# A change to a kernel

A Trainium2 kernel in raw Bass. Each change is traced through the code before it is run; then its result is given, and at the end why.

## The inputs

From the reference program:

~~~python
D_MODEL = 1024
BATCH = 1
SEQ = 128
DEPTH = 2
DEC_BATCH = 1
DEC_SEQ = 512
PAST_LEN = 256
GRID_W = 64
MIX_WIDTH = D_MODEL
ATT_WIDTH = MIX_WIDTH // 2
CONV_WIDTH = MIX_WIDTH - ATT_WIDTH
N_ATT_HEADS = 4
V_HEAD_DIM = ATT_WIDTH // N_ATT_HEADS
QK_HEAD_DIM = V_HEAD_DIM // 2
N_CONV_GROUPS = 8
CONV_K = 3
ROPE_BASE = 10000.0
D_FF = 2816
N_EXPERTS = 8
TOP_K = 2
D_FF_EXPERT = 1408
N_DENSE = (DEPTH + 1) // 2
N_MOE = DEPTH // 2
N_MOD = 6
Q_BLOCK = 128
NORM_EPS = 1e-6
IN_COLS = 3 * ATT_WIDTH + 3 * CONV_WIDTH
kernel_name = 'hybrid_diffattn_shortconv_prefix_dit_step'
_drawn_inputs = setup_inputs
def setup_inputs(seed: int = 0) -> dict:
    key = jax.random.key(seed)
    ks = jax.random.split(key, 21)
    f32 = jnp.float32
    def nrm(k, shape, s):
        return jax.random.normal(k, shape, f32) * s
    return {
        'x_prompt': nrm(ks[0], (BATCH, SEQ, D_MODEL), 1.0),
        'x_sample': nrm(ks[1], (DEC_BATCH, DEC_SEQ, D_MODEL), 1.0),
        'cache_k': nrm(ks[2], (DEC_BATCH, DEPTH, PAST_LEN, N_ATT_HEADS, 2, QK_HEAD_DIM), 1.0),
        'cache_v': nrm(ks[3], (DEC_BATCH, DEPTH, PAST_LEN, N_ATT_HEADS, V_HEAD_DIM), 1.0),
        'c': nrm(ks[4], (DEC_BATCH, D_MODEL), 1.0),
        'c_ctx': nrm(ks[5], (D_MODEL,), 1.0),
        'w_ada': nrm(ks[6], (DEPTH, D_MODEL, N_MOD * D_MODEL), 0.5 * D_MODEL ** -0.5),
        'b_ada': nrm(ks[7], (DEPTH, N_MOD * D_MODEL), 0.01),
        'norm_mix_g': 1.0 + nrm(ks[8], (DEPTH, D_MODEL), 0.02),
        'norm_ffn_g': 1.0 + nrm(ks[9], (DEPTH, D_MODEL), 0.02),
        'w_in': nrm(ks[10], (DEPTH, D_MODEL, IN_COLS), D_MODEL ** -0.5),
        'lambda_qk': nrm(ks[11], (DEPTH, 4, QK_HEAD_DIM), 0.1),
        'subln_g': 1.0 + nrm(ks[12], (DEPTH, V_HEAD_DIM), 0.02),
        'conv_w': nrm(ks[13], (DEPTH, CONV_K, CONV_WIDTH), CONV_K ** -0.5),
        'w_out': nrm(ks[14], (DEPTH, MIX_WIDTH, D_MODEL), MIX_WIDTH ** -0.5),
        'w_gu_dense': nrm(ks[15], (N_DENSE, D_MODEL, 2 * D_FF), D_MODEL ** -0.5),
        'w_down_dense': nrm(ks[16], (N_DENSE, D_FF, D_MODEL), D_FF ** -0.5),
        'w_router': nrm(ks[17], (N_MOE, D_MODEL, N_EXPERTS), D_MODEL ** -0.5),
        'w_gu_moe': nrm(ks[18], (N_MOE, N_EXPERTS, D_MODEL, 2 * D_FF_EXPERT), D_MODEL ** -0.5),
        'w_down_moe': nrm(ks[19], (N_MOE, N_EXPERTS, D_FF_EXPERT, D_MODEL), D_FF_EXPERT ** -0.5),
        'final_g': 1.0 + nrm(ks[20], (D_MODEL,), 0.02),
    }
def setup_inputs(seed=0):
    import zlib
    import numpy as np
    out = dict(_drawn_inputs(seed))
    spreads = {}
    factors = {'norm_mix_g': 2.804,
     'norm_ffn_g': 3.576,
     'subln_g': 24.885,
     'final_g': 8.812,
     'cache_k': 8.0,
     'cache_v': 8.0}
    for name, (base, spread) in spreads.items():
        noise = np.random.default_rng([zlib.crc32(name.encode()), seed]).standard_normal(out[name].shape)
        drawn = base * np.exp(spread * noise) if base else spread * noise
        out[name] = __import__('jax').numpy.asarray(drawn.astype(out[name].dtype))
    for name, factor in factors.items():
        out[name] = (out[name] * factor).astype(out[name].dtype)
    return out
~~~

## The kernel

This version passes the check below. Parts that the changes do not touch are left out, as marked.

~~~python
from contextlib import ExitStack
import concourse.bass as bass
from concourse import mybir
P = 128
D = 1024
KB = D // P
CTX, LAT, PAST = 128, 512, 256
T = CTX + LAT
HALF = T // 2
TA = T + 4
TT = T // P
NKEY = LAT + PAST
# ... lines 13 to 15 left out
HEADS, QK, VH = 4, 64, 128
CONV_BLOCKS = 4
# ... lines 18 to 40 left out
SEGMENTS = [(0, slice(0, CTX), slice(0, CTX), 0), (0, slice(CTX, HALF), slice(CTX, HALF), 1),
            (1, slice(0, HALF), slice(HALF, T), 1)]
TOKENS_OF = [(slice(0, CTX), 0), (slice(CTX, T), 1)]
# ... lines 44 to 116 left out
def mingle(items, groups, counts, allowed, quads={}):
    steps = [(g, k) for g in groups for k in range(KB)]
    at, done = {items.index(item): [row] for item, row in quads.items()}, 0
    for i, count in enumerate(counts):
# ... lines 121 to 129 left out
    for i, item in enumerate(items):
# ... lines 131 to 143 left out
for _c, (_kind, _j) in enumerate(IN_KINDS):
# ... lines 145 to 165 left out
            count += 1
        out.append(at[key])
    return out, count
IN_ITEMS = {l: numbered(IN_SEQ[l]) for l in range(LAYERS)}
DENSE_ITEMS = numbered(DENSE)
DENSE_BLOCKS = blocks_of(DENSE)
PAD, ROT = {}, {}
def plan():
    at, n, q, g = {}, 0, 0, 0
    for l in range(LAYERS):
        items, chunks = IN_ITEMS[l]
        steps = [("ada", 0, len(ADA_FIRST), 5)] if l == 0 else []
        steps += [("norm1", 0, l, l), ("in", chunks, len(items), len(items)),
                 ("sub", 0, HEADS, None), ("out", OUT_CH, OUT_CH, OUT_CH), ("norm2", 0, 1, 1)]
        if l % 2 == 0:
            steps += [("ffn", DENSE_ITEMS[1], len(DENSE), DENSE_BLOCKS[1])]
        else:
            steps += [("route", 0, 3 + TT, 3 + TT),
                      ("ffn", MAIN_N, MAIN_Q, MAIN_G)]
        for name, dn, dq, dg in steps:
            if dg is None:
                ROT[l], PAD[l] = g % 4, 1
                dg = 1
            at[l, name] = (n, q, g)
            n, q, g = n + dn, q + dq, g + dg
    return at
AT = plan()
NORM_AT = [(0, ADA_FIRST.index(("norm", 0, 0)), ADA_BLOCK["norm", 0]), AT[0, "norm2"], AT[1, "norm1"],
           AT[1, "norm2"]]
SPREAD_AT = [ADA_FIRST.index(("spread", 0, 0))]
ROWS_AT = [AT[0, "ada"][1] + ADA_FIRST.index(("rows", 0, 0))] + [
# ... lines 197 to 204 stand in the diff
def hybrid_step(nc, xT, condT, ada_w, in_w, out_w, gu_w, down_w, router_w, b_ada, g_mix, g_ffn, g_fin, lam_qk,
                subln, conv_w, kcT, vc, cos, sin, ident, iota, below, moe_down_w, y, newk, newv):
    with ExitStack() as ctx:
        def sb(name, shape, dt=F32, c=ctx):
            return c.enter_context(nc.sbuf_tensor(name, shape, dt))
        def sem(name):
            return ctx.enter_context(nc.semaphore(name))
        x = sb("x", [P, KB, T])
        with ExitStack() as ops:
            a_hi = sb("a_hi", [P, KB, TA], F32R, c=ops)
            a_lo = sb("a_lo", [P, KB, T], F32R, c=ops)
        yab = sb("yab", [P, 2, TT, D])
        yab_end = sb("yab_end", [P, KB * (TA - T)])
        ht = yab[:, 0]
        hraw = yab[:, 1].rearrange("p a b -> p (a b)").rearrange("p (k t) -> p k t", k=KB)
        raw = sb("raw", [P, RAW, CHUNK])
        w_hi = sb("w_hi", [P, SPLIT, CHUNK], F32R)
        w_lo = sb("w_lo", [P, SPLIT, CHUNK], F32R)
        with ExitStack() as cat_h:
            cc_hi = sb("cc_hi", [P, CONV_BLOCKS, T], F32R, c=cat_h)
        st = sb("st", [P, 2, T])
        tt = sb("tt", [P, 2, T])
        sq = sb("sq", [P, 2, T])
        ss = sb("ss", [P, T])
        diag = sb("diag", [P, TT, P])
        rms = sb("rms", [P, HEADS, TT])
        eps = sb("eps", [P, 1])
        cos_s = sb("cos_s", [P, LAT])
        sin_s = sb("sin_s", [P, LAT])
        ones = sb("ones", [P, P])
        idn = sb("idn", [P, P])
# ... lines 236 to 260 left out
        convw = sb("convw", [P, LAYERS, 3, CONV_BLOCKS])
        nbias = sb("nbias", [P, 4])
        rsum = sb("rsum", [P, HEADS, TT, 2])
        rinv = sb("rinv", [P, 2])
        cmix = sb("cmix", [P, 2])
        ssq = sb("ssq", [P, HEADS, TT])
        reps = sb("reps", [P, HEADS, TT])
# ... lines 268 to 285 left out
        room = sb("room", [P, EXPERTS])
# ... lines 287 to 294 left out
        with ExitStack() as mix:
            with ExitStack() as cat_a:
                ca_hi = sb("ca_hi", [P, HEADS, T], F32R, c=cat_a)
                ca_lo = sb("ca_lo", [P, HEADS, T], F32R, c=cat_a)
            kT = sb("kT", [P, HEADS, KCOLS], c=mix)
            qT = sb("qT", [P, HEADS, T], c=mix)
            vtok = sb("vtok", [P, KT, HEADS * VH], c=mix)
            with ExitStack() as vs:
                vT = sb("vT", [P, HEADS, T], c=vs)
            pr = sb("pr", [P, 2, 2, NKEY], c=mix)
            with ExitStack() as cat_c:
                cc_lo = sb("cc_lo", [P, CONV_BLOCKS, T], F32R, c=cat_c)
            gcx = sb("gcx", [P, CONV_BLOCKS, T], c=mix)
            pT = sb("pT", [P, 2, NKEY], c=mix)
            ada_raw = sb("ada_raw", [P, QUAD, D], c=mix)
        ada_acc = ada_raw[:, 2:4, :]
        att = ada_raw[:].rearrange("p a b -> p (a b)")[:, 0:HEADS * T].rearrange("p (h t) -> p h t", h=HEADS)
        lq = pr[:].rearrange("p a b c -> p (a b c)")[:, HEADS * T:].rearrange("p (l c) -> p l c", l=LAYERS)
# ... lines 313 to 333 left out
            before = sb("before", [P, TT + 1, EXPERTS], c=moe)
# ... lines 335 to 359 left out
        def cat_operand(k):
            return (ca_hi[:, k, :], ca_lo[:, k, :]) if k < HEADS else (cc_hi[:, k - HEADS, :], cc_lo[:, k - HEADS, :])
# ... lines 362 to 364 left out
        def turned_weights(l):
            return ps[:, (ROT[l] + 3) % 4].rearrange("p b c -> p (b c)")[:, 0:NKEY]
        def outputs(l):
            return ps[:, (ROT[l] + 3) % 4, 1, NKEY - 512:512].rearrange("p (a b) -> p a b", a=2)
# ... lines 369 to 407 left out
        ahi_done = sem("ahi_done")
# ... lines 409 to 413 left out
        conv_ready = sem("conv_ready")
# ... lines 415 to 428 left out
        att_ready = sem("att_ready")
# ... lines 430 to 505 left out
        operand = {}
        for l in range(LAYERS):
            for what, k in (("h1", KB), ("cat", KB), ("h2", KB), ("act", 2 * FB if l % 2 == 0 else 0)):
                if l % 2 and what == "h2":
                    k = 0
                operand[l, what] = count
                count += k
        @block.sync
        def _(sp):
# ... lines 515 to 540 left out
            for l in range(LAYERS):
                w = 0
                for item, c in IN_ITEMS[l][0]:
# ... lines 544 to 546 left out
                    if c == RAW:
# ... lines 548 to 550 left out
                        else:
                            sp.wait_ge(pv_done, l * NS)
# ... lines 553 to 561 left out
                sp.dma_start(newk[l], kT[:, :, 0:CTX]).then_inc(k_out, 16)
                sp.wait_ge(vt_ready, 4 * (l + 1))
                sp.dma_start(newv[l], vT[:, :, 0:CTX]).then_inc(v_out, 16)
# ... lines 565 to 573 left out
                if l % 2 == 0:
                    sp.wait_ge(alo_done, operand[l, "cat"] + KB)
# ... lines 576 to 580 left out
                else:
# ... lines 582 to 586 left out
                    def store_tokens(shared=()):
                        for t in range(TT):
                            for hf in range(2):
                                four, toks = slice(4 * hf, 4 * hf + 4), slice(t * P, (t + 1) * P)
                                if t in shared and hf == 1:
                                    sp.wait_ge(yblk_act, shared.index(t) + 1)
# ... lines 593 to 606 left out
                    sp.wait_ge(alo_done, operand[l, "cat"] + KB)
# ... lines 608 to 615 left out
                    for t in (0, 1, 3, 4, 2):
                        if t in ROWS_BY_POOL:
                            sp.wait_ge(ht_pool, ROWS_BY_POOL.index(t) + 1)
                        else:
                            sp.wait_ge(ht_dve, ROWS_BY_DVE.index(t) + 1)
# ... lines 621 to 649 left out
        def _(pe):
# ... lines 651 to 663 left out
            def project_out(l, opnd):
                n0, q0, g0 = AT[l, "out"]
                order = [4, 5, 6, 7, 0, 1, 2, 3]
                for c in range(2, OUT_CH):
                    pe.wait_ge(lo_done, n0 + c + 1)
                    open_block(g0 + c)
                    for j, k in enumerate(order):
# ... lines 671 to 749 left out
            for l in range(LAYERS):
                if l == 0:
                    n0, q0, g0 = AT[l, "ada"]
                    pe.wait_ge(cs_ready, 1)
                    for kind, grp, q in ADA_FIRST:
                        spread_done = (kind, grp, q) in ADA_FIRST[ADA_FIRST.index(("spread", 0, 0)) + 1:]
# ... lines 756 to 773 left out
                def scores(*ms):
                    todo = []
                    for m in ms:
                        if m >= 2 * NS:
                            continue
                        if m >= 3:
                            pe.wait_ge(exp_done, 2 * l * NS + m - 2)
                        nk = STEPS[m // 2][3]
                        todo += [(c0, m, min(nk, c0 + 512), min(nk, c0 + 512) == nk) for c0 in range(0, nk, 512)]
                    for c0, m, c1, last in sorted(todo):
                        h, t, k0, nk = STEPS[m // 2]
# ... lines 785 to 791 left out
                two_blocks([(n0, g0), (n0 + 1, g0 + 1)], operand[l, "h1"], 2 * l if l else None)
                for b, (item, c) in enumerate(IN_ITEMS[l][0]):
# ... lines 794 to 832 left out
                def weigh_values(i):
                    h, t, k0, nk = STEPS[i]
                    pe.wait_ge(pt_ready, l * NS + i + 1)
# ... lines 836 to 846 left out
                def first_chunks(cs_, j0, j1):
                    for j in range(j0, j1):
                        k = order[j]
                        pe.wait_ge(alo_done, operand[l, "cat"] + j + 1)
# ... lines 851 to 855 left out
                for i, (h, t, k0, nk) in enumerate(STEPS):
# ... lines 857 to 859 left out
                    if i == NS - 1:
                        pe.wait_ge(exp_done, 2 * (l + 1) * NS - 2)
                        pe.wait_ge(lo_done, on0 + 1)
                        first_chunks([0], 0, HEADS)
                    pe.wait_ge(comb_done, l * NS + i + 1)
                    if i > 0:
                        pe.wait_ge(pt_ready, l * NS + i)
                    if i > 1:
                        pe.wait_ge(att_ready, l * NS + i - 1)
# ... lines 869 to 875 left out
                pe.wait_ge(att_ready, l * NS + NS - 1)
                weigh_values(NS - 1)
                pe.wait_ge(exp_done, 2 * (l + 1) * NS)
                pe.wait_ge(lo_done, on0 + 2)
                first_chunks([1], 0, HEADS)
                for h in range(HEADS):
                    pe.wait_ge(att_norm, HEADS * l + h + 1)
                    if h >= 2:
                        pe.wait_ge(alo_done, operand[l, "cat"] + HEADS + h - 1)
# ... lines 885 to 888 left out
                    if h:
                        first_chunks([0, 1], HEADS + h - 1, HEADS + h)
                first_chunks([0, 1], KB - 1, KB)
                project_out(l, operand[l, "cat"])
                n0, q0, g0 = AT[l, "ffn"]
                if l % 2 == 0:
                    two_blocks([(n0, g0), (n0 + 1, g0 + 1)], operand[l, "h2"], 2 * l + 1)
                    for i, (item, c) in enumerate(DENSE_ITEMS[0]):
# ... lines 897 to 914 left out
                        for pos, k in pieces:
                            if down and b == 2 * FB:
                                pe.wait_ge(alo_done, operand[l, "act"] + half * FB + k + 1)
# ... lines 918 to 921 left out
                else:
# ... lines 923 to 1028 left out
                    def scatter_on(g, t, hf, hi_count):
                        for part, ready in ((ey_hi, ahi_done), (ey_lo, alo_done)):
# ... lines 1031 to 1037 left out
                    def turn_tokens(g, pooled=(), warm_up=0):
                        for t in range(TT):
# ... lines 1040 to 1042 left out
                            if t in pooled:
                                pe.wait_ge(pool_scaled, pooled.index(t) + 1)
# ... lines 1045 to 1055 left out
                    def main_expert(part):
                        oo = operand[l, "act"]
# ... lines 1058 to 1112 left out
                    def expert(u, it, now):
                        nn, qq, gg = mn + u * UNIT_CH, mq + u * len(EXPERT), mg + u * EXPERT_BLOCKS
                        oo = operand[l, "act"] + u * EXPERT_OPERANDS
# ... lines 1116 to 1157 left out
                    with pe.If(pe.value_load(most_i[0:1, 0:1], min_val=0, max_val=EXPERTS) < 1):
                        main_expert(MAIN[len(START):])
                        lg = g0 + MAIN_G
                        last_lo = operand[l, "act"] + LO_BASE[-1]
# ... lines 1162 to 1177 left out
                    with pe.Else():
# ... lines 1179 to 1181 left out
                        pe.wait_ge(alo_done, operand[l, "act"] + GENERAL * EXPERT_OPERANDS)
# ... lines 1183 to 1190 left out
        def _(act):
            def split_hi(n, q, it=0, pern=0, perq=0):
# ... lines 1193 to 1196 left out
                nc.scalar.activation(w_hi[:, s, :], raw[:, n % RAW, :], ACT.Copy).then_inc(hi_done, 1)
# ... lines 1198 to 1211 left out
            def keep_rstd():
                act.wait_ge(mm_done, SPREAD_AT[0] + 1)
                nc.scalar.activation(rstd, ps[:, NORM_AT[0][2] % 4, :, 0:HALF], ACT.Copy).then_inc(rstd_ready, 1)
# ... lines 1215 to 1219 left out
            def gained(i, kb):
                l, which = i // 2, i % 2
                if kb == 0:
                    act.wait_ge(mod_ready, i + 1)
                    nc.scalar.activation(a_hi[:, :, T:T + 2], mods[:, l, 3 * which * KB:(3 * which + 1) * KB, :], ACT.Copy)
                if i:
                    act.wait_ge(x_new, KB * (i - 1) + kb + 1)
                for toks, c in TOKENS_OF:
                    ins = nc.scalar.activation(a_hi[:, kb, toks], x[:, kb, toks], ACT.Copy,
                                               scale=gains[:, l, which, kb, c:c + 1])
                ins.then_inc(ahi_done, 1)
            def gained_raw(kb):
# ... lines 1232 to 1234 left out
                for toks, c in TOKENS_OF:
                    ins = nc.scalar.activation(hraw[:, kb, toks], x[:, kb, toks], ACT.Copy,
# ... lines 1237 to 1242 left out
            def take_rows(grp, g0):
                nc.scalar.activation(mrow, ps[:, (g0 + ADA_BLOCK["rows", grp]) % 4, 0, 0:QCOLS], ACT.Copy)\
# ... lines 1245 to 1248 left out
            for l in range(LAYERS):
                if l == 0:
# ... lines 1251 to 1258 left out
                    act.wait_ge(mm_done, q0 + ADA_FIRST.index(("turn", 0, 0)) + 1)
# ... lines 1260 to 1268 left out
                for b, (item, c) in enumerate(IN_ITEMS[l][0]):
# ... lines 1270 to 1272 left out
                    if kind in ("k", "q", "v", "gc"):
                        buf = {"k": kT, "q": qT, "v": vT, "gc": gcx}[kind]
                        act.wait_ge(in_scaled, IN_CH * l + c + 1)
                        biased(buf[:, j, 0:T], ACT.Identity, c % 8, QK ** -0.5 if kind == "q" else 1.0)\
                            .then_inc({"k": kq_raw, "q": kq_raw, "v": vt_ready, "gc": gcx_ready}[kind], 1)
                if l == 0:
                    act.wait_ge(tok_set, 1)
                    nc.scalar.activation(tok[:, :, 0], tokf[:], ACT.Copy).then_inc(tok_hi, 1)
                act.wait_ge(lam_sum, LAYERS)
                nc.scalar.activation(lexp[:, l, :], lsum[:, l, :], ACT.Exp).then_inc(lam_exp, 1)
                act.wait_ge(v_out, 16 * (l + 1))
                act.wait_ge(mm_done, q0 + IN_SEQ[l].index(("turn", 3)) + 1)
                def exponentials(m):
                    i, s = m // 2, m % 2
                    nk = STEPS[i][3]
                    act.wait_ge(max_done, 2 * l * NS + m + 1)
                    if i >= 2:
                        act.wait_ge(tr_done, l * NS + i - 1)
                    nc.scalar.activation(pr[:, i % 2, s, 0:nk], score_rows(l, m)[:, 0:nk], ACT.Exp,
                                         bias=nbias[:, m % 4:m % 4 + 1],
                                         accum_out=rsum[:, STEPS[i][0], STEPS[i][1], s:s + 1])\
                        .then_inc(exp_done, 1)
                def take_tail(i):
                    nk = STEPS[i][3]
                    if i >= 2:
                        act.wait_ge(pv_done, l * NS + i - 1)
                    if nk > 512:
                        act.wait_ge(tr_tail, TAILS * l + tails(i))
                        nc.scalar.activation(pT[:, i % 2, 512:nk], turned_weights(l)[:, 512:nk], ACT.Copy).then_inc(pt_tail, 1)
                def take_transposed(i):
                    nk = STEPS[i][3]
                    act.wait_ge(tr_done, l * NS + i + 1)
# ... lines 1305 to 1311 stand in the diff
                for i in range(NS):
                    exponentials(2 * i)
                    if i >= 1:
                        take_tail(i - 1)
# ... lines 1316 to 1327 stand in the diff
                square_head(HEADS - 1)
                act.wait_ge(att_ms, l + 1)
                nc.scalar.activation(rms[:], ssq[:], ACT.Sqrt, scale=1.0 / VH).then_inc(att_root, 1)
                n0, q0, g0 = AT[l, "sub"]
                for h in range(HEADS):
                    act.wait_ge(mm_done, q0 + h + 1)
                    if h == 0:
                        act.wait_ge(k_out, 16 * (l + 1))
                    flat = ps[:, (ROT[l] + (3, 0)[h % 2]) % 4].rearrange("p b c -> p (b c)")
                    nc.scalar.activation(ca_hi[:, h, :], flat[:, 0:T], ACT.Copy, scale=subgs[:, l:l + 1])\
                        .then_inc(ahi_done, 1)
                n0, q0, g0 = AT[l, "out"]
                for c in range(OUT_CH):
                    if l == 0 or c < OUT_CH - 2:
                        split_hi(n0 + c + 2, q0 + c)
                    square(2 * l + 1, c)
                    if l == 0:
                        gained(1, c)
                    else:
                        gained_raw(c)
                if l == 0:
                    keep_root(1)
                else:
                    root(3, D)
                n0, q0, g0 = AT[l, "ffn"]
                if l % 2 == 0:
                    for i, (item, c) in enumerate(DENSE_ITEMS[0]):
                        if c is not None:
                            split_hi(n0 + c + 2, q0 + i)
                        if item[0] == "ada":
                            continue
# ... lines 1359 to 1370 left out
                        else:
                            act.wait_ge(t_done, ff + 1)
                            nc.scalar.activation(act_hi[:, f, :], tt[:, f % 2, :], ACT.Copy).then_inc(ahi_done, 1)
                else:
                    rn, rq, rg = AT[l, "route"]
                    act.wait_ge(mm_done, rq + 1)
                    nc.scalar.activation(lgT[:, T:T + 2], ps[:, rg % 4, 1, HALF:HALF + 2], ACT.Copy)
                    nc.scalar.activation(lgT[:, 0:T].rearrange("p (a b) -> p a b", a=2), ps[:, rg % 4, :, 0:HALF],
                                         ACT.Copy).then_inc(lgT_ready, 1)
                    act.wait_ge(rms_ready, 1)
                    for b, t in ((3, 1), (4, 2)):
                        act.wait_ge(mm_done, rq + b + 1)
                        nc.scalar.activation(ht[:, t, :].rearrange("p (a b) -> p a b", a=2), ps[:, (rg + b) % 4], ACT.Copy,
# ... lines 1384 to 1387 left out
                    nc.scalar.activation(grouped[:, :, :, 0], gates[:], ACT.Copy).then_inc(gates_hi, 1)
                    def slots_of(slot, u, i):
                        rows = slice(0, ROWS[i])
                        nc.scalar.activation(selT[rows, u, i, 0:512], ps[rows, slot, 0, :], ACT.Copy)
                        nc.scalar.activation(selT[rows, u, i, 512:T], ps[rows, slot, 1, 0:T - 512], ACT.Copy)
                        nc.scalar.activation(gsl[rows, u, i, :], ps[rows, slot, 1, 256:258], ACT.Copy)\
                            .then_inc(selT_ready, 1)
                    def gathered(slot, i, rows_, size):
                        nc.scalar.activation(
                            rows_[:, 4 * i:4 * i + 4, 0, :].rearrange("p (a k) c -> p a k c", a=2),
                            ps[:, slot, :, 0:2 * size].rearrange("p a (k c) -> p a k c", k=2), ACT.Copy)\
                            .then_inc(ahi_done, 1)
                    def last_outputs_hi():
                        for hf in range(2):
                            for st_ in range(ST):
                                rows, cols = slice(0, ROWS[st_]), slice(512 * hf, 512 * (hf + 1))
                                act.wait_ge(ey_scaled, ST * hf + st_ + 1)
                                nc.scalar.activation(ey_hi[rows, st_, cols], ey[rows, st_, cols], ACT.Copy)\
                                    .then_inc(ahi_done, 1)
                    def scale_rows(t, src):
                        act.wait_ge(rinv_ready, t + 1)
                        nc.scalar.activation(yab[:, 0, t, :].rearrange("p (a b) -> p a b", a=2), src, ACT.Copy,
                                             scale=trms[:, t:t + 1]).then_inc(rows_scaled, 1)
                    def token_roots(seeded=(), pooled=()):
# ... lines 1412 to 1415 left out
                        for t in range(TT):
                            if t >= 2 and t - 2 not in pooled:
                                scale_rows(t - 2, source(t - 2))
                            if t in seeded:
                                act.wait_ge(mm_done, q0 + MAIN_Q + LAST_ORDER.index((t, 1)) + 1)
# ... lines 1421 to 1430 left out
                    def outputs_hi(g, u):
                        for st_ in range(ST):
                            rows = slice(0, ROWS[st_])
                            nc.scalar.activation(ey_hi[rows, st_, :].rearrange("p (a b) -> p a b", a=2),
                                                 ps[rows, (g + st_) % 4], ACT.Copy,
                                                 scale=gslot[rows, u, st_:st_ + 1]).then_inc(ahi_done, 1)
                    def main_expert(part):
                        before_q = 0
                        for kind, e, i, q, g, c in part:
# ... lines 1440 to 1454 left out
                            elif kind == "comb":
# ... lines 1456 to 1458 left out
                                nc.scalar.activation(yab[:, 0, i, :], yab[:, 0, i, :], ACT.Copy, scale=g1[:, i:i + 1])\
                                    .then_inc(weighed, 1)
                            elif kind == "gu" and i % 2 == 0:
                                act.wait_ge(mm_done, q0 + q + 1)
                                act.wait_ge(t_done, FC0 + done - 2)
                                nc.scalar.activation(st[:, f % 2, 0:some], ps[:, slot, 0, some:2 * some], ACT.Copy)\
                                    .then_inc(gate_part, 1)
                            elif kind == "xt":
# ... lines 1467 to 1470 left out
                                nc.scalar.activation(x_tok[:, i, :].rearrange("p (a b) -> p a b", a=2), ps[:, slot],
                                                     ACT.Copy).then_inc(xt_done, 1)
                                if i == TT - 1 and part is MAIN:
                                    split_hi(n0, q0)
                            elif kind == "gu":
# ... lines 1476 to 1478 left out
                                if f:
                                    nc.scalar.activation(ea[:, f - 1, 0:some], tt[:, (f - 1) % 2, 0:some], ACT.Copy)\
                                        .then_inc(ahi_done, 1)
                                act.wait_ge(mm_done, q0 + q + 1)
                                nc.scalar.activation(tt[:, f % 2, CAP:CAP + some], ps[:, slot, 0, some:2 * some], ACT.Copy)\
                                    .then_inc(up_part, 1)
                                if f == FB - 1:
                                    act.wait_ge(t_done, FC0 + done)
                                    nc.scalar.activation(ea[:, f, 0:some], tt[:, f % 2, 0:some], ACT.Copy)\
                                        .then_inc(ahi_done, 1)
                                    if e == LAST_E:
                                        nc.scalar.activation(warm[:], eps[:], ACT.Sqrt)
                            elif kind == "down" and i == FB - 1:
                                if e < LAST_E:
# ... lines 1493 to 1495 left out
                                    nc.scalar.activation(ey[:, 0, :].rearrange("p (a b) -> p a b", a=2), ps[:, slot],
                                                         ACT.Copy).then_inc(ey_ready, 1)
                                else:
# ... lines 1499 to 1501 left out
                                    nc.scalar.activation(ey[0:some, 1, :].rearrange("p (a b) -> p a b", a=2),
                                                         ps[BASE:BASE + some, (g0 + g + 1) % 4], ACT.Copy)\
# ... lines 1504 to 1506 left out
                    def expert(u, it, now):
# ... lines 1508 to 1510 left out
                        for j, (kind, i, b, c) in enumerate(EXPERT):
# ... lines 1512 to 1520 left out
                            elif kind == "gu" and i % 2 == 0:
# ... lines 1522 to 1524 left out
                                nc.scalar.activation(st[:, f % 2, 0:CAP], ps[:, slot, 0, CAP:2 * CAP], ACT.Copy)\
                                    .then_inc(gate_part, 1)
                            elif kind == "gu":
# ... lines 1528 to 1531 left out
                                if f:
                                    nc.scalar.activation(ea[:, f - 1, 0:CAP], tt[:, (f - 1) % 2, 0:CAP], ACT.Copy)\
                                        .then_inc(ahi_done, 1)
                                act.wait_ge(mm_done, qq + j + 1 + perq * now)
                                nc.scalar.activation(tt[:, f % 2, CAP:2 * CAP], ps[:, slot, 0, CAP:2 * CAP], ACT.Copy)\
                                    .then_inc(up_part, 1)
                                if f == FB - 1:
                                    act.wait_ge(t_done, ff + f + 1 + 2 * FB * now)
                                    nc.scalar.activation(ea[:, f, 0:CAP], tt[:, f % 2, 0:CAP], ACT.Copy).then_inc(ahi_done, 1)
# ... lines 1541 to 1549 left out
                    with act.If(act.value_load(most_i[0:1, 0:1], min_val=0, max_val=EXPERTS) < 1):
                        main_expert(MAIN)
                        token_roots(SEEDED, POOLED)
                        for t in SHARED:
                            act.wait_ge(mm_done, q0 + MAIN_Q + 2 * TT + t + 1)
                            for kb in range(4, KB):
                                ins = nc.scalar.activation(x[:, kb, t * P:(t + 1) * P],
                                                           ps[:, (g0 + MAIN_G + TT + t) % 4, 1, (kb - 4) * P:(kb - 3) * P],
                                                           ACT.Copy, scale=gfin[:, kb:kb + 1])
                            ins.then_inc(yblk_act, 1)
                    with act.Else():
# ... lines 1561 to 1563 left out
                        for t in range(TT):
                            act.wait_ge(hst_in[t % 2], 16 * (t // 2 + 1))
                            nc.scalar.activation(ht_hi[:, t, :], hst[:, t % 2, :], ACT.Copy).then_inc(hst_hi, 1)
# ... lines 1567 to 1573 left out
        def _(pool):
# ... lines 1575 to 1650 left out
            def load_modulation(groups):
                for grp in groups:
                    for k in range(KB):
                        m = KB * (grp - 3) + k
                        if grp == groups[0] and k < 2:
                            if grp == 3:
                                pool.wait_ge(mm_done, ROWS_AT[2] + 1)
                            else:
                                pool.wait_ge(alo_done, operand[0, "cat"] + KB)
# ... lines 1660 to 1680 left out
            for i, t in enumerate(ROWS_BY_POOL):
# ... lines 1682 to 1692 left out
        def _(dve):
            chain = [0]
            def link(ins):
                chain[0] += 1
                ins.then_inc(dve_step, 1)
                dve.wait_ge(dve_step, chain[0])
# ... lines 1699 to 1703 left out
            def lo_part(dst, full, hi, done):
                dve.wait_ge(ahi_done, done)
                nc.vector.tensor_tensor(dst, full, hi.bitcast(F32), ALU.subtract).then_inc(alo_done, 1)
# ... lines 1707 to 1719 left out
            def gained_lo(i, kb, opnd):
                l, which = i // 2, i % 2
                dve.wait_ge(ahi_done, opnd + kb + 1)
# ... lines 1723 to 1749 left out
            def residual(l, g, gate, d, x_sem=None):
                for n, (hf, cols, toks, c) in enumerate(SEGMENTS):
# ... lines 1752 to 1782 left out
                    link(nc.vector.tensor_tensor(mrow, mrow, ps[:, g % 4, 0, 0:QCOLS], ALU.add))
                dve.wait_ge(blk_free, g)
                dve.sem_inc(blk_free, 1)
                if grp > 2 or q_ == 1:
                    dve.sem_inc(row_done, 1)
            def weigh_modulation(item):
                for grp, k in WEIGHED[item]:
                    m = KB * (grp - 3) + k
                    dve.wait_ge(ada_in[m % 2], 16 * (m // 2 + 1))
                    if m:
                        dve.wait_ge(ada_done, m)
                    if k == 0 and grp > 3:
                        dve.wait_ge(mm_done, ROWS_AT[grp - 1] + 1)
                    for c in range(2):
                        part, share = ada_raw[:, m % 2, :], cs[:, k, c:c + 1]
                        if k == 0:
                            ins = nc.vector.tensor_scalar(ada_acc[:, c, :], part, share, None, ALU.mult)
                        else:
                            ins = nc.vector.scalar_tensor_tensor(ada_acc[:, c, :], part, share, ada_acc[:, c, :],
                                                                 op0=ALU.mult, op1=ALU.add)
                    ins.then_inc(ada_done, 1)
            def lambda_sums(l):
                link(nc.vector.tensor_tensor(lp[:, 0:QK], lq[:, l, 0:QK], lq[:, l, QK:2 * QK], ALU.mult))
                link(nc.vector.tensor_tensor(lp[:, QK:], lq[:, l, 2 * QK:3 * QK], lq[:, l, 3 * QK:], ALU.mult))
                nc.vector.tensor_reduce(lsum[:, l, :], lp[:].rearrange("p (a b) -> p a b", a=2), AX, ALU.add)\
                    .then_inc(lam_sum, 1)
                link(nc.vector.tensor_scalar(subgs[:, l:l + 1], subg[:, l:l + 1], 1.0 - LAM_INIT[l], None,
                                             ALU.mult))
            def token_numbers():
                link(nc.vector.tensor_tensor(lp[:], iot[:, 0:P], idn[:], ALU.mult))
                link(nc.vector.tensor_reduce(pcol[:], lp[:], AX, ALU.add))
                link(nc.vector.tensor_scalar(tokf[:], iot[:, 0:TT], float(P), pcol[:, 0:1], ALU.mult, ALU.add))
                nc.vector.tensor_copy(tok_u[:], tokf[:]).then_inc(tok_set, 1)
                link(nc.vector.tensor_scalar(room[:], iot[:, 0:EXPERTS], -8.0, 200.0, ALU.mult, ALU.add))
                link(nc.vector.tensor_scalar(room[:], room[:], 100.0, None, ALU.min))
                link(nc.vector.memset(room[:, 0:1], float(CAP)))
            nc.vector.memset(cs[:], 0.0).then_inc(cs_clear, 1)
            for i in range(3):
                nc.vector.memset(pick[:, i:i + 1], float(i == 1))
            dve.wait_ge(consts_in, 16 * 3)
            nc.vector.tensor_copy(fold[:].rearrange("p (j z) -> p j z", z=2),
                                  idn[:].rearrange("p (j r) -> p j r", r=32)[:, :, 0:2]).then_inc(fold_ready, 1)
            nc.vector.tensor_reduce(four_sum[:], idn[:].rearrange("p (j r) -> p r j", r=32)[:, 0:EXPERTS, :], AX, ALU.add)\
                .then_inc(four_ready, 1)
            for l in range(LAYERS):
                if l == 0:
                    n0, q0, g0 = AT[l, "ada"]
                    reciprocal_root(0)
                    dve.wait_ge(row_done, 1)
                    dve.sem_inc(blk_free, 1)
                    modulation(l, 0, g0 + ADA_BLOCK["turn", 0], q0 + ADA_FIRST.index(("turn", 0, 0)))
                    dve.wait_ge(row_done, 2)
                    dve.sem_inc(blk_free, 1)
                    modulation(0, 1, AT[0, "ada"][2] + ADA_BLOCK["turn", 1],
                               AT[0, "ada"][1] + ADA_FIRST.index(("turn", 1, 0)), 1)
                    split_lo(0)
                    for kb in range(KB):
                        gained_lo(0, kb, operand[0, "h1"])
                        if kb == 0:
                            split_lo(1)
                else:
                    gained_lo(2, KB - 1, operand[l, "h1"])
                n0, q0, g0 = AT[l, "in"]
                lat = slice(CTX, T)
                swp, cv = tt[:, 1, 0:LAT], tt[:, 0, :]
                def row_max(m):
                    if m >= 2 * NS:
                        return
                    dve.wait_ge(scores_done if m % 2 else scores_even, l * NS + m // 2 + 1)
                    nc.vector.tensor_reduce(nbias[:, m % 4:m % 4 + 1], score_rows(l, m)[:, 0:STEPS[m // 2][3]], AX, ALU.max,
# ... lines 1853 to 1857 left out
                def combine(i):
                    h, t, k0, nk = STEPS[i]
                    b = i % 2
                    dve.wait_ge(exp_done, 2 * (l * NS + i + 1))
# ... lines 1862 to 1867 left out
                for b, (item, c) in enumerate(IN_ITEMS[l][0]):
# ... lines 1869 to 1905 left out
                    elif kind in ("v", "gc"):
                        if kind == "v" and j == 0 and l:
                            dve.wait_ge(tr_done, l * NS)
                        dve.wait_ge(mm_done, q0 + b + 1)
                        scaled((vT if kind == "v" else gcx)[:, j, :], slot, c % 8).then_inc(in_scaled, 1)
# ... lines 1911 to 1917 left out
                    elif kind == "xin":
# ... lines 1919 to 1923 left out
                        link(with_bias(gcx[:, j, :], tt[:, 1, :], c % 8, gcx[:, j, :]))
                    else:
                        last = j == CONV_BLOCKS - 1
# ... lines 1927 to 1929 left out
                        link(nc.vector.tensor_scalar(cv, gcx[:, j, :], convw[:, l, 1, j:j + 1], None, ALU.mult))
                        for lo, hi in ((0, CTX), (CTX, T)):
                            link(nc.vector.scalar_tensor_tensor(cv[:, lo + 1:hi], gcx[:, j, lo:hi - 1],
                                                                convw[:, l, 0, j:j + 1], cv[:, lo + 1:hi],
                                                                op0=ALU.mult, op1=ALU.add))
                            link(nc.vector.scalar_tensor_tensor(cv[:, lo:hi - 1], gcx[:, j, lo + 1:hi],
                                                                convw[:, l, 2, j:j + 1], cv[:, lo:hi - 1],
                                                                op0=ALU.mult, op1=ALU.add))
                        if last:
                            row_max(2)
                            lambda_of_layer()
                            combine(0)
                        dve.wait_ge(mm_done, q0 + b + 1)
                        scaled(tt[:, 1, :], slot, c % 8).then_inc(in_scaled, 1)
                        dve.wait_ge(in_scaled, done)
                        dve.sem_inc(blk_free, 1)
                        if last:
                            row_max(3)
                            row_max(4)
                        if last:
                            combine(1)
                            row_max(5)
                            row_max(6)
                        link(with_bias(gcx[:, j, :], tt[:, 1, :], c % 8, cv))
                        dve.sem_inc(conv_ready, 1)
                def take_output(i):
                    h, t, _, _ = STEPS[i]
                    dve.wait_ge(pv_done, l * NS + i + 1)
                    nc.vector.tensor_copy(att[:, h, t * P:(t + 1) * P], outputs(l)[:, i % 2, :]).then_inc(att_ready, 1)
                def sum_head(h):
                    dve.wait_ge(att_sq, HEADS * l + h + 1)
                    nc.vector.tensor_reduce(ssq[:, h, :], sq[:, h % 2, :].rearrange("p (t c) -> p t c", c=VH), AX, ALU.add)\
                        .then_inc(att_sum, 1)
                for i in range(NS):
                    if i >= 2:
                        combine(i)
# ... lines 1966 to 1976 stand in the diff
                take_output(NS - 1)
                sum_head(HEADS - 1)
                dve.wait_ge(att_sum, HEADS * (l + 1))
                nc.vector.tensor_tensor(ssq[:], ssq[:], reps[:], ALU.add).then_inc(att_ms, 1)
                sn, sq0, sg = AT[l, "sub"]
                dve.wait_ge(att_root, l + 1)
                link(nc.vector.reciprocal(rms[:], rms[:]))
                def scale_head(h):
                    each = att[:, h, :].rearrange("p (t c) -> p t c", c=VH)
                    nc.vector.tensor_tensor(each, each, rms[:, h, :].unsqueeze(2).broadcast_to([P, TT, VH]), ALU.mult)\
                        .then_inc(att_norm, 1)
                scale_head(0)
                for h in range(HEADS):
                    if h + 1 < HEADS:
                        scale_head(h + 1)
                    dve.wait_ge(ahi_done, operand[l, "cat"] + HEADS + h + 1)
                    flat = ps[:, (ROT[l] + (3, 0)[h % 2]) % 4].rearrange("p b c -> p (b c)")
                    nc.vector.scalar_tensor_tensor(ca_lo[:, h, :], flat[:, 0:T], subgs[:, l:l + 1],
                                                   ca_hi[:, h, :].bitcast(F32), op0=ALU.mult, op1=ALU.subtract)\
                        .then_inc(alo_done, 1)
                if PAD[l]:
                    dve.sem_inc(blk_free, PAD[l])
                n0, q0, g0 = AT[l, "out"]
                for c in range(OUT_CH):
                    if l == 0 or c < OUT_CH - 2:
                        split_lo(n0 + c + 2)
                    if l == 0 and c:
                        gained_lo(1, c - 1, operand[0, "h2"])
                    dve.wait_ge(mm_done, q0 + c + 1)
                    residual(l, g0 + c, 2, c, x_new)
                if l == 0:
                    gained_lo(1, KB - 1, operand[0, "h2"])
# ... lines 2009 to 2011 left out
                if l % 2 == 0:
                    for i, (item, c) in enumerate(DENSE_ITEMS[0]):
# ... lines 2014 to 2021 left out
                        opnd = operand[l, "act"] + u * FB
# ... lines 2023 to 2026 left out
                        if b >= 2 * FB:
                            if u == 1 and b > 2 * FB:
                                gained_lo(2, b - 2 * FB - 1, operand[1, "h1"])
# ... lines 2030 to 2040 left out
                        else:
                            if f:
                                lo_part(act_lo[:, f - 1, :], tt[:, (f - 1) % 2, :], act_hi[:, f - 1, :], opnd + f)
# ... lines 2044 to 2050 left out
                            if f == FB - 1:
                                lo_part(act_lo[:, f, :], tt[:, f % 2, :], act_hi[:, f, :], opnd + FB)
                else:
                    rn, rq, rg = AT[l, "route"]
                    def scaled_rows(t):
                        dve.wait_ge(ht_scaled, ROWS_BY_POOL.index(t) + 1)
                        dve.sem_inc(blk_free, 1)
                    def shifted_rows(b, t):
# ... lines 2059 to 2064 left out
                        dve.wait_ge(ht_dve, ROWS_BY_DVE.index(t) + 1)
# ... lines 2066 to 2124 left out
                    def overflow():
                        link(nc.vector.tensor_tensor(pairs, totals.unsqueeze(1).broadcast_to([P, EXPERTS, EXPERTS]),
                                                     room[:].unsqueeze(2).broadcast_to([P, EXPERTS, EXPERTS]), ALU.is_gt))
# ... lines 2128 to 2143 left out
                    def expert_lo(e, f, some, done):
                        full, hi = tt[:, f % 2, 0:some], ea[:, f, 0:some]
                        if e == 0:
                            lo_part(ea[:, f, CAP:CAP + some], full, hi, done)
                            return
                        dve.wait_ge(ahi_done, done)
# ... lines 2150 to 2158 left out
                    def last_conditions():
                        dve.wait_ge(slots_in, 16 * ST)
                        for st_ in range(ST):
                            rows = slice(0, ROWS[st_])
                            link(nc.vector.tensor_copy(cond_f[rows, st_:st_ + 1], slot_rows[rows, st_, LAST_E:EXPERTS]))
                            link(nc.vector.tensor_scalar(cond_f[rows, st_:st_ + 1], cond_f[rows, st_:st_ + 1],
                                                         float(CTX), None, ALU.is_ge))
# ... lines 2166 to 2168 left out
                    def gathered_lo(slot, i, done, rows_, size):
                        dve.wait_ge(ahi_done, done)
# ... lines 2171 to 2181 left out
                    def outputs_lo(g, u, done0):
                        for st_ in range(ST):
                            done = done0 + st_ + 1
                            dve.wait_ge(ahi_done, done)
# ... lines 2186 to 2195 left out
                    def last_outputs(g, done0):
                        dve.wait_ge(gate_of_in, 16 * ST)
                        dve.wait_ge(yg_out, 16 * ST * LAST_E)
                        for hf in range(2):
# ... lines 2200 to 2209 left out
                            for st_ in range(ST):
                                rows = slice(0, ROWS[st_])
                                dve.wait_ge(ahi_done, done0 + ST * hf + st_ + 1)
# ... lines 2213 to 2245 left out
                    def weights_of_experts():
# ... lines 2247 to 2250 left out
                        for o, share in enumerate((g1, g2)):
# ... lines 2252 to 2276 left out
                    def main_expert(part):
                        oo = operand[l, "act"]
# ... lines 2279 to 2370 left out
                    def expert(u, it, now):
                        nn, qq, gg = mn + u * UNIT_CH, mq + u * len(EXPERT), mg + u * EXPERT_BLOCKS
                        oo = operand[l, "act"] + u * EXPERT_OPERANDS
                        pern, perq, perg, pero = 2 * UNIT_CH, 2 * len(EXPERT), 2 * EXPERT_BLOCKS, 2 * EXPERT_OPERANDS
                        ff = FC0 + u * FB
                        for j, (kind, i, b, c) in enumerate(EXPERT):
# ... lines 2377 to 2398 left out
                            elif kind == "gu":
                                f = i // 2
                                if f:
                                    lo_part(ea_two[:, f - 1, 1, :], tt[:, (f - 1) % 2, 0:CAP], ea_two[:, f - 1, 0, :],
# ... lines 2403 to 2414 left out
                                if f == FB - 1:
                                    lo_part(ea_two[:, f, 1, :], tt[:, f % 2, 0:CAP], ea_two[:, f, 0, :],
# ... lines 2417 to 2431 left out
                    with dve.If(dve.value_load(most_i[0:1, 0:1], min_val=0, max_val=EXPERTS) < 1):
                        main_expert(MAIN_REST)
                        for t in range(2, TT):
# ... lines 2435 to 2439 left out
                            add_tokens(t, g0 + MAIN_G + t, q0 + MAIN_Q + LAST_ORDER.index((t, 1)) + 1)
# ... lines 2441 to 2476 left out
def kernel(**inputs):
# ... lines 2478 to 2487 left out
    I = {k: np.asarray(v) for k, v in inputs.items()}
# ... lines 2489 to 2519 left out
    kc = I["cache_k"][0].reshape(LAYERS, PAST, HEADS, P).transpose(0, 3, 2, 1)
    vc = I["cache_v"][0].reshape(LAYERS, PAST // P, P, HEADS * VH).transpose(0, 2, 1, 3)
# ... lines 2522 to 2534 left out
    outs = [("y", (P, KB, T)), ("newk", (LAYERS, P, HEADS, CTX)), ("newv", (LAYERS, P, HEADS, CTX))]
# ... lines 2536 to 2539 left out
    newk = np.asarray(r["newk"]).transpose(0, 3, 2, 1).reshape(1, LAYERS, CTX, HEADS, 2, QK)
    newv = np.asarray(r["newv"]).transpose(0, 3, 2, 1).reshape(1, LAYERS, CTX, HEADS, VH)
    return arr(y[:CTX])[None], arr(y[CTX:])[None], arr(newk), arr(newv)
~~~

## The check

Each version is built for the chip and then run in the instruction-level simulator with its race detector on. The run must end, and the outputs must be finite and agree with the reference within bounds. A version can fail by a data race, a semaphore race, a deadlock, NaN or inf, wrong values, a read of memory that it has not written, or a refusal by the build. The simulator fills memory that was never written with NaN and refuses most reads of bytes that still belong to an earlier tile.

## Change 1, to the kernel above

~~~diff
--- before.py
+++ after.py
@@ -197,8 +197,9 @@
     AT[_l, _stage][1] + _i for _l, _stage, _seq in ((0, "in", IN_SEQ[0]), (0, "ffn", DENSE))
     for _i, _item in enumerate(_seq) if _item[:2] == ("ada", "rows")]
 ROWS_FIRST = [AT[0, "ada"][1] + ADA_FIRST.index(("rows", _g, _q)) for _g in range(2) for _q in range(2)]
-STEPS = [(h, t, 0, CTX) if t == 0 else (h, t, CTX, NKEY) for h in range(HEADS) for t in range(TT)]
+STEPS = [(h, 0, 0, CTX) for h in range(HEADS)] + [(h, t, CTX, NKEY) for h in range(HEADS) for t in range(1, TT)]
 NS = len(STEPS)
+HEAD_END = [max(i for i, step in enumerate(STEPS) if step[0] == h) for h in range(HEADS)]
 def tails(i):
     return sum(nk > 512 for _, _, _, nk in STEPS[:i + 1])
 TAILS = tails(NS - 1)
@@ -1305,7 +1306,7 @@
                     nc.scalar.activation(pT[:, i % 2, 0:min(nk, 512)], turned_weights(l)[:, 0:min(nk, 512)], ACT.Copy)\
                         .then_inc(pt_ready, 1)
                 def square_head(h):
-                    act.wait_ge(att_ready, l * NS + (h + 1) * TT)
+                    act.wait_ge(att_ready, l * NS + HEAD_END[h] + 1)
                     if h >= 2:
                         act.wait_ge(att_sum, HEADS * l + h - 1)
                     nc.scalar.activation(sq[:, h % 2, :], att[:, h, :], ACT.Square).then_inc(att_sq, 1)
@@ -1316,12 +1317,11 @@
                     exponentials(2 * i + 1)
                     if i >= 1:
                         take_transposed(i - 1)
-                    if i % 5 == 0:
-                        j = i // 5
-                        act.wait_ge(conv_ready, 4 * l + j + 1)
-                        nc.scalar.activation(cc_hi[:, j, :], gcx[:, j, :], ACT.Copy).then_inc(ahi_done, 1)
-                    if i % 5 == 2 and i > 5:
-                        square_head(i // 5 - 1)
+                    if i < CONV_BLOCKS:
+                        act.wait_ge(conv_ready, 4 * l + i + 1)
+                        nc.scalar.activation(cc_hi[:, i, :], gcx[:, i, :], ACT.Copy).then_inc(ahi_done, 1)
+                    if i - 3 in HEAD_END:
+                        square_head(HEAD_END.index(i - 3))
                 nc.scalar.activation(warm[:], eps[:], ACT.Sqrt)
                 take_tail(NS - 1)
                 take_transposed(NS - 1)
@@ -1966,11 +1966,10 @@
                         take_output(i - 2)
                         row_max(2 * i + 3)
                         row_max(2 * i + 4)
-                    if i % 5 == 0:
-                        j = i // 5
-                        lo_part(cc_lo[:, j, :], gcx[:, j, :], cc_hi[:, j, :], operand[l, "cat"] + j + 1)
-                    if i % 5 == 3 and i > 5:
-                        sum_head(i // 5 - 1)
+                    if i < CONV_BLOCKS:
+                        lo_part(cc_lo[:, i, :], gcx[:, i, :], cc_hi[:, i, :], operand[l, "cat"] + i + 1)
+                    if i - 4 in HEAD_END:
+                        sum_head(HEAD_END.index(i - 4))
                 link(nc.vector.scalar_tensor_tensor(reps[:], rsum[:, :, :, 0], EPS * VH, rsum[:, :, :, 0],
                                                     op0=ALU.mult, op1=ALU.mult))
                 take_output(NS - 2)
~~~

### Trace

Step 1. The hunks in order.
- Hunk 1: `STEPS` is permuted, with the four context steps (h, 0, 0, 128) first and the 16 latent steps (h, t, 128, 768) after. `HEAD_END` is new.
- Hunk 2: `square_head` waits on `att_ready` at `l * NS + HEAD_END[h] + 1`.
- Hunk 3 (ACT): the `cc_hi[:, j, :]` copies of `gcx` move from i = 0, 5, 10, 15 to i = 0, 1, 2, 3. `square_head` moves to i - 3 in `HEAD_END`.
- Hunk 4 (DVE): the `cc_lo` parts move to i = 0..3, and `sum_head` moves to i - 4 in `HEAD_END`.

Step 2. Numbers of hunk 1. NS = 20. Indices 0..3 are t = 0 of heads 0..3, 4..7 are head 0, 8..11 head 1, 12..15 head 2 and 16..19 head 3. `HEAD_END` = [7, 11, 15, 19]. `TAILS` = 16, as before the change, since four steps of 20 have nk = 128. tails(3) = 0 and tails(4) = 1, so the tail count is cumulative over any order. `rsum`, `ssq` and `att` are indexed by (h, t), so the permutation reaches every cell once.

Step 3. Does `square_head` see whole heads? Waits for l = 0 are 8, 12, 16, 20. `take_output` runs in order of i on DVE and head h's last block is step `HEAD_END[h]`, while its t = 0 block is step h, earlier. The counts cover both.

ACT runs head 0 at i = 10, head 1 at 14, head 2 at 18 and head 3 after the loop. DVE sums at 11, 15 and 19, then after the loop. `square_head(2)` needs `att_sum` >= 1, given by DVE at i = 11; `square_head(3)` needs 2, given at i = 15. The two halves of `sq` are therefore guarded.

At ACT i = 10 `att_ready` must reach 8, which is `take_output(7)` at DVE i = 9. That needs `exp_done` 20, issued at ACT i = 9, and `pv_done` 8, which needs `pt_ready` 8 from ACT i = 8. No cycle there.

Step 4. Can the earlier `conv_ready` waits lock up? ACT waits for 1, 2, 3, 4 at i = 0..3. The fourth increment follows `combine(1)`, `row_max(5)` and `row_max(6)` on DVE. `combine(1)` needs `exp_done` 4, from ACT i = 0 and 1, where only conv_ready 1 and 2 are awaited; those come from earlier conv items. DVE i = 1 waits for the second `ahi_done` of the "cat" group, which ACT gives after `take_transposed(0)`. That needs `tr_done` 1, resting on `comb_done` 1 from `combine(0)`, already issued. DVE i = 2 needs `exp_done` 6, and ACT i = 2 needs `max_done` 6, from `row_max(5)`. ACT i = 3 needs `max_done` 8, from `row_max(7)` at DVE i = 2, which comes before `lo_part` of block 2. No cycle shows in the printed lines.

Step 5. Which bytes does `cc_hi` own? It is allocated under `with ExitStack() as cat_h:`, and that block closes on the next line, so `st`, `tt`, `sq` follow from the same address. The same idiom with `a_hi`/`a_lo` can be added up: 8*644*4 + 8*640*4 = 20608 + 20480 = 41088 bytes, and `yab` + `yab_end` = 40960 + 128 = 41088. These are deliberate overlays.

For `cc_hi`: 4*640*4 = 10240 bytes, and `st` is 5120 and `tt` 5120. Hence
- `cc_hi[:, 0]` = `st[:, 0]`, `cc_hi[:, 1]` = `st[:, 1]`,
- `cc_hi[:, 2]` = `tt[:, 0]`, `cc_hi[:, 3]` = `tt[:, 1]`.

So moving the copies forward matters for whatever still uses `tt`.

Step 6. Who uses `tt` then? The DVE code has `swp, cv = tt[:, 1, 0:LAT], tt[:, 0, :]`. For the last conv item (j = 3) DVE writes `cv` with `tensor_scalar` and four `scalar_tensor_tensor`, then runs in order:
- `row_max(2)`, `lambda_of_layer()`, `combine(0)`,
- `scaled(tt[:, 1, :], ...)`, `row_max(3)`, `row_max(4)`,
- `combine(1)`, `row_max(5)`, `row_max(6)`,
- `link(with_bias(gcx[:, j, :], tt[:, 1, :], c % 8, cv))`, which is handed `cv`,
- `dve.sem_inc(conv_ready, 1)`, the fourth.

`cc_hi[:, 3]` at ACT i = 3 waits for conv_ready 4, after the last use of `tt`. That one is covered.

Step 7. Is `cc_hi[:, 2]` covered at ACT i = 2? ACT's waits up to that write, l = 0:
- `exponentials(4)`: `max_done` 5 and `tr_done` 1,
- `take_tail(1)`: nk = 128 and i < 2, so no wait,
- `exponentials(5)`: `max_done` 6, which is `row_max(5)`,
- `take_transposed(1)`: `tr_done` 2, from PE trip 1, whose printed waits are `comb_done` 2 and `pt_ready` 1,
- `conv_ready` 3, from item j = 2.

The newest DVE event among these is `row_max(5)`. The read of `cv` stands behind `row_max(6)`, later on the DVE queue. The signals that would cover it include conv_ready 4, `comb_done` 3 and the "cat" `alo_done`, and none is awaited. ACT and DVE are separate engines, ordered only by semaphores as the Trainium skill's architecture page states. ACT may therefore write `tt[:, 0, :]` while or before `with_bias` reads `cv`.

In the old order this copy stood at i = 10, behind `max_done` 22, which DVE signals many trips after `with_bias`. The new position drops that cover. The same holds for l = 1.

Step 8. Can anything unseen in PE trip 1 close it? PE would have to wait on a DVE signal later than `with_bias`. Its printed waits there are `comb_done` 2 and `pt_ready` 1, and `scores` waits only on `exp_done`. Lines 857 to 859 and 869 to 875 are left out. The old code needed no such wait, as `cc_hi[:, 2]` was far off.

Step 9. Remaining places. `cc_hi[:, 1]` at i = 1 lands on `st[:, 1]`; no printed line of the "in" stage uses `st`. `cc_lo` uses the same DVE queue as `gcx`, and its bytes lie in the closed `cat_c` overlay under `gcx`: 10240 bytes each, so `cc_lo[:, j]` covers `gcx[:, j]`. `lo_part` j reads and writes only block j, after ACT's read has raised `ahi_done`. That is safe in the new order too.

Steps 1 to 3 now need heads 1 to 3 of `kT` and `qT` early. `IN_SEQ` and the early score calls are left out, so this stays open.

Step 10. Weighing. The counts of the head ends and the cross-engine cycle check hold. The unordered pair is ACT's write of `cc_hi[:, 2, :]` over `tt[:, 0, :]` against DVE's read of `cv` in the last convolution item. A race detector should report it; wrong values would be only a consequence on some schedules. The forecast is a data race in SBUF.

Verdict before the run: it fails with a data race (chance of passing: 10 in 100).

### Result

The version failed with a data race.

~~~text
RaceCondition: Single-core race (core 0)
WRITE(cc_hi) without proper synchronization with prior op READ(tt) which is DVE instruction #251, but this WRITE is only synchronized with DVE instructions through #249.
Prior Instruction I-22437 : DVE TensorScalarPtr out=[dt.float32@gcx_set+1920:[[2560, 128], [1, 128]]] in=[dt.float32@tt_set+640:[[1280, 128], [1, 128]], dt.float32@bcol_set+14:[[16, 128], [1, 1]], dt.float32@tt_set:[[1280, 128], [1, 128]]] op0=AluOpType.add reverse0=False op1=AluOpType.mult reverse1=False apply_transpose=False is_tensor_scalar_addr=False is_scalar_tensor_tensor=True is_tensor_tensor_scan=False negate_second_output=False 
Current Instruction I-17922 : ACT Activation wait:S[conv_ready]>=3 out=[dt.float32r@cc_hi_set+1280:[[2560, 128], [1, 640]]] in=[dt.float32@gcx_set+1280:[[2560, 128], [1, 640]], 0, 1, 0] func=ActivationFunctionType.Copy  update:S[ahi_done]++1
~~~

## Trying a fix

Step 7 found this: `cc_hi_set+1280` is block 2, written after `conv_ready` >= 3, while DVE instruction #251 is `with_bias` for block 3 (`gcx_set+1920`), still reading `cv` at `tt_set`. Blocks 2 and 3 both overlay `tt`, so both need `conv_ready` 4.

~~~diff
--- before.py
+++ after.py
@@ -1319,5 +1319,5 @@
                         take_transposed(i - 1)
                     if i < CONV_BLOCKS:
-                        act.wait_ge(conv_ready, 4 * l + i + 1)
+                        act.wait_ge(conv_ready, 4 * l + (i + 1 if i < 2 else CONV_BLOCKS))
                         nc.scalar.activation(cc_hi[:, i, :], gcx[:, i, :], ACT.Copy).then_inc(ahi_done, 1)
                     if i - 3 in HEAD_END:
~~~

The fourth `conv_ready` follows the last `with_bias`, so block 2 is written after `cv` is read. The wait should not deadlock: DVE's preceding `combine(1)` needs `exp_done` 4, and `scores` for `row_max(6)` needs the same count, while ACT has reached 6 and given `pt_ready` 2. Blocks 0 and 1 lie on `st`. The remaining risk is a later fault from the permuted heads, such as head 3 of `kT` or `qT`, in left-out lines. Chance of passing: 79 in 100.

The patched version passed the check.

The pass confirms that waiting for the fourth `conv_ready` at i = 2 ends the race without a deadlock in the simulator, and that no later fault shows in its left-out lines there; the patched version was not run on a chip. The patch cures the fault. It gives up the chance to copy block 2, and to run `exponentials(6)` behind it on ACT, before the last convolution item ends; block 3 already waited for 4, and blocks 0 and 1 are unchanged.

## Why change 1 failed

The rule is the one on the Trainium skill's architecture page: engines run in parallel and only semaphores order them. A count that shows the source block of `gcx` ready need not cover the last use of another tensor on the destination's bytes: here 3 does not, and 4 does. Before the change the copy of block 2 stood at i = 10, where ACT's later waits on DVE happened to cover the read of `cv`. A chip could overwrite `cv` before it is read, so it can be harmed (not run).

The trace in hindsight. The forecast before the first run was right. Steps 5 to 7 decided it: the layout put `cc_hi[:, 2]` on `tt[:, 0]`, and ACT's waits at i = 2 stopped short of the read. Both rested partly on left-out lines and inference, and the message settles them for this pair. Step 8's doubt, that an unseen PE wait might close the race, is settled: none did. The doubts on a cycle in step 4 and on early `kT` and `qT` use in step 9 are answered for the simulator by the patched version, which keeps the new `STEPS` order.

To carry over. When a write into an overlaid buffer moves earlier, find the last read and the last write of every earlier tensor on those bytes, and check that the write is ordered after them, by its own wait, by an earlier wait on its engine or through another engine. A wait for the write's own source may not be enough.
